# A change to a kernel

A Trainium2 kernel in Tile. Each change is traced through the code before it is run; then its result is given, and at the end why.

## The inputs

From the reference program:

~~~python
D_MODEL = 1024
BATCH = 1
SEQ = 512
DEPTH = 1
CHUNK = 64
POOL_WIDTH = D_MODEL // 2
POOL_GROUPS = 4
POOL_GROUP_DIM = POOL_WIDTH // POOL_GROUPS
POOL_WINDOWS = (2, 4, 8, 16)
CONV_WIDTH = D_MODEL // 2
CONV_K = 31
D_FF = 4 * D_MODEL
IN_COLS = POOL_WIDTH + 2 * CONV_WIDTH + 2 * D_MODEL
EPS = 1e-6
DEPTH_2 = 2
N_A_LAYERS = DEPTH_2 // 2
N_B_LAYERS = DEPTH_2 - N_A_LAYERS
A_HEADS = 8
A_DK = 128
A_DV = 128
A_CONV = 4
A_CHUNK = 64
A_QK = A_HEADS * A_DK
A_V = A_HEADS * A_DV
A_IN = 2 * A_QK + 2 * A_V + 2 * A_HEADS
B_HEADS = 16
B_KV_HEADS = 4
B_GROUP = B_HEADS // B_KV_HEADS
B_DH = 64
B_WINDOW = 128
B_BLOCK = 128
FFN_DIM = 2816
FFN_CONV = 3
_drawn_inputs = setup_inputs
def setup_inputs(seed=0):
    out = dict(first_inputs(seed))
    for name, value in second_inputs(seed + 1).items():
        if name != "x":
            out[name + "_2"] = value
    return out
def setup_inputs(seed=0):
    import zlib
    import numpy as np
    out = dict(_drawn_inputs(seed))
    spreads = {}
    factors = {'conv_ln_b': 5.376,
     'a_onorm_2': 3.128,
     'kv_norm_2': 4.917,
     'kv_b_2': 5.575,
     'b_norm_2': 8.0,
     'b_b_q_2': 8.0,
     'b_b_o_2': 14.699,
     'f_conv_b_2': 4.492,
     'b_sinks_2': 8.0}
    for name, (base, spread) in spreads.items():
        noise = np.random.default_rng([zlib.crc32(name.encode()), seed]).standard_normal(out[name].shape)
        drawn = base * np.exp(spread * noise) if base else spread * noise
        out[name] = __import__('jax').numpy.asarray(drawn.astype(out[name].dtype))
    for name, factor in factors.items():
        out[name] = (out[name] * factor).astype(out[name].dtype)
    return out
~~~

## The kernel

This version passes the check below. Parts that the changes do not touch are left out, as marked.

~~~python
from contextlib import ExitStack
from itertools import chain, islice
import numpy as np
import concourse.bass as bass
import concourse.tile as tile
from concourse import mybir
from concourse._compat import with_exitstack
F32 = mybir.dt.float32
F32R = mybir.dt.float32r
I32 = mybir.dt.int32
AF = mybir.ActivationFunctionType
ALU = mybir.AluOpType
PSUM = bass.MemoryType.PSUM
P = 128
S = 512
D = 1024
NT = D // P
NB = S // P
EPS = 1e-6
CONV_K = 31
WINDOWS = (2, 4, 8, 16)
FH = 2816
NH = FH // P
HEADS = 8
NEG = -1.0e30
def _stream(w, order=None):
    k, m = w.shape[0] // P, w.shape[1] // P
    t = w.reshape(k, P, m, P).transpose(2, 0, 1, 3)
    if order is not None:
        t = t[np.asarray(order)]
    t = t.reshape(k * m // 8, 8, P, P).transpose(0, 2, 1, 3)
    return np.ascontiguousarray(t.reshape(k * m // 8, P, 8 * P))
def _col(v):
    return v.reshape(-1, P).T
def _taps(w):
    k, c = w.shape
    return w.reshape(k, c // P, P).transpose(2, 1, 0).reshape(P, -1)
EARLY = 12
W_IN_ORDER = [c for j in range(4) for c in (4 + j, 8 + j)] + [
    c for j in range(8) for c in (12 + j, 20 + j)]
W_IN_ORDER[8 + EARLY:8 + EARLY] = range(4)
A_IN_ORDER = [c for h in range(8) for c in (8 + h, h, 16 + h)] + list(range(24, 32))
F_UP_ORDER = [c for j in range(NH) for c in (j, NH + j)]
HALVES = slice(0, S // 2), slice(S // 2, S)
SPLIT = 24
AHEAD = 5
VECS = {}
TAIL = (1.0, 1.4, 2.0, 3.0)
STAGES = ("mixer1", "mlp1", "delta", "ffn0", "attn", "ffn1", "final")
def _pack(i):
    f = {k: np.asarray(v) for k, v in i.items()}
    vecs = {
        "g_mix_pre": _col(f["norm_mix_pre"][0]),
# ... lines 54 to 78 left out
    for k, v in vecs.items():
        VECS[k] = (o, v.shape[1])
        o += v.shape[1]
    a = {"vecs": np.ascontiguousarray(np.concatenate(list(vecs.values()), axis=1))}
    a["xT"] = np.ascontiguousarray(f["x"][0].T.reshape(NT, P, S))
    a["w_in"] = _stream(f["w_in"][0], W_IN_ORDER)
    a["pool_w"] = np.ascontiguousarray(f["pool_w"][0].transpose(1, 0, 2).reshape(P, 4 * P))
    a["w_pool_out"] = _stream(f["w_pool_out"][0])
    a["w_conv_out"] = _stream(f["w_conv_out"][0])
# ... lines 88 to 91 left out
    a["w_down1"] = _stream(wd[2048:])
    cnt = np.zeros((P, 64), np.float32)
    for g, w in enumerate(WINDOWS):
        cnt[:, g * 16:g * 16 + w] = 1.0 / np.arange(1, w + 1, dtype=np.float32)
    a["cnt"] = cnt
    a["ident"] = np.eye(P, dtype=np.float32)
    w = f["a_w_in_2"][0]
    a["a_w_in"] = _stream(w[:, :4096], A_IN_ORDER)
    ba = np.zeros((D, P), np.float32)
    ba[:, :16] = w[:, 4096:]
    a["a_w_ba"] = _stream(ba)
    a["a_rows"] = np.ascontiguousarray(np.broadcast_to(
        np.concatenate([f["a_A_log_2"][0], f["a_dt_bias_2"][0]])[None], (P, 16)))
    a["a_w_out"] = _stream(f["a_w_out_2"][0])
    for n in range(2):
        a[f"f_up{n}"] = _stream(f["f_w_up_2"][n], F_UP_ORDER)
        a[f"f_down{n}"] = _stream(f["f_w_down_2"][n])
    a["kw"] = _stream(f["kv_w_2"][:, :256])
    a["vw"] = np.ascontiguousarray(f["kv_w_2"][:, 256:].reshape(2, 4, P, 256).transpose(0, 2, 1, 3).reshape(2, P, 1024))
    a["vb"] = np.ascontiguousarray(np.broadcast_to(f["kv_b_2"][None, 256:], (P, 256)))
    a["wq"] = _stream(_qperm(f["b_w_q_2"][0]))
    a["wo"] = _stream(np.ascontiguousarray(_qperm(f["b_w_o_2"][0].T).T))
    so = _qperm(np.repeat(f["b_sinks_2"][0], 64))[::64]
    a["sinks"] = np.ascontiguousarray(np.broadcast_to(so[None], (P, 16)))
    dist = np.arange(P)[:, None] + P - np.arange(2 * P)[None, :]
    a["dist"] = np.where((dist >= 0) & (dist < P), -dist, NEG).astype(np.float32)
    i = np.arange(P)
    a["tri"] = (i[:, None] <= i[None, :]).astype(np.float32)
    a["negtri"] = np.where(i[:, None] <= i[None, :], 0.0, NEG).astype(np.float32)
    lev = [(((i[:, None] // (2 * s)) == (i[None, :] // (2 * s))) & ((i[:, None] // s) % 2 == 1)
            & ((i[None, :] // s) % 2 == 0)) for s in (1, 2, 4, 8, 16, 32, 64)]
    lev[0] = lev[0].T
    a["levels"] = np.ascontiguousarray(-np.stack(lev, axis=1).reshape(P, 7 * P).astype(np.float32))
    return a
def _qperm(w):
    idx = []
    for base in (0, 8):
        for j in range(4):
            for h in (base + j, base + 4 + j):
                idx.extend(range(h * 64, h * 64 + 64))
    return w[..., np.asarray(idx)]
class OutProj:
    LEAD = 3
    def __init__(self, net, src, xs, done):
        self.net, self.xs, self.done, self.k = net, xs, done, 0
        self.st = net.stream(src, NT)
        self.ps = None
    def head(self, upto):
        if self.ps is None:
            self.ps = [self.net.acc() for _ in range(self.LEAD)]
        while self.k < upto:
            for m, ps in enumerate(self.ps):
                self.net.mm3(ps, self.st(m, self.k), self.xs[self.k], self.k == 0, self.k == NT - 1)
                yield
            self.k += 1
    def rest(self):
        for _ in self.head(NT):
            pass
        for m, ps in enumerate(self.ps):
            self.done(m, ps)
        for m in range(self.LEAD, NT):
            self.done(m, self.net.lin(self.st, m, self.xs))
class Net:
    def __init__(self, ctx, tc, a, out, stages):
        self.tc, self.nc, self.a, self.out, self.stages = tc, tc.nc, a, out, stages
        e = ctx.enter_context
        self.cp = e(tc.tile_pool(name="cp", bufs=1))
        self.wp = e(tc.tile_pool(name="wp", bufs=3))
        self.xp = e(tc.tile_pool(name="xp", bufs=NT))
        self.hp = e(tc.tile_pool(name="hp", bufs=44))
        self.ctx = ctx
        self.tp = e(tc.tile_pool(name="tp", bufs=6))
        self.sp = e(tc.tile_pool(name="sp", bufs=12))
        self.n = 0
        self.carry = self.begun = None
        self.lead = 3
        self.marks = [0]
        self.slot = 0
    def name(self, s):
        self.n += 1
        return f"{s}{self.n}"
    def const(self, src, dt=F32):
        t = self.cp.tile(list(src.shape), dt, name=self.name("c"))
        self.nc.sync.dma_start(out=t, in_=src)
        return t
    def hconst(self, src):
        t = self.hid()[:, :src.shape[1]]
        self.nc.sync.dma_start(out=t, in_=src)
        return t
    def hid(self, dt=F32):
        return self.hp.tile([P, S], dt, tag="hid", name=self.name("h"))
    def tmp(self, dt=F32):
        return self.tp.tile([P, S], dt, tag="tmp", name=self.name("t"))
    def small(self, w=NB):
        return self.sp.tile([P, w], F32, tag="sm", name=self.name("s"))
    def acc(self):
        return self.ps.tile([P, S], F32, tag="mm", name=self.name("m"))
    def aux(self):
        return self.pa.tile([P, S], F32, tag="aux", name=self.name("a"))
    def vec(self, name, j=0):
        o, _ = VECS[name]
        return self.vecs[:, o + j:o + j + 1]
    def weights(self, src, cols=8 * P):
        nc = self.nc
        raw = self.wp.tile([P, 8 * P], F32, tag="wr", name=self.name("wr"), bufs=3)[:, :cols]
        wh = self.wp.tile([P, 8 * P], F32R, tag="wh", name=self.name("wh"))[:, :cols]
        wl = self.wp.tile([P, 8 * P], F32R, tag="wl", name=self.name("wl"))[:, :cols]
        p = self.tc.cur_priority
        self.marks.append(p)
        with self.tc.high_priority(offset=p - self.marks[max(0, len(self.marks) - self.lead)]):
            nc.sync.dma_start(out=raw, in_=src)
            nc.scalar.copy(out=wh, in_=raw)
            nc.vector.tensor_tensor(out=wl, in0=raw, in1=wh.bitcast(F32), op=ALU.subtract)
        return wh, wl
    def later(self, step):
        p = self.tc.cur_priority
        self.slot = max(self.slot, p) + step
        return self.tc.high_priority(offset=p - self.slot)
    def stream(self, src, kt):
        units = {}
        def block(m, k):
            b = m * kt + k
            u, o = divmod(b, 8)
            if u not in units:
                units[u] = self.weights(src[u])
            wh, wl = units[u]
            return wh[:, o * P:(o + 1) * P], wl[:, o * P:(o + 1) * P]
        return block
    def mm3(self, ps, w, x, start, stop):
        nc = self.nc
        nc.tensor.matmul(ps, lhsT=w[0], rhs=x[0], start=start, stop=False)
        nc.tensor.matmul(ps, lhsT=w[0], rhs=x[1], start=False, stop=False)
        nc.tensor.matmul(ps, lhsT=w[1], rhs=x[0], start=False, stop=stop)
    def lin_steps(self, st, m, xs, done):
        ps = self.acc()
        n = len(xs)
        for k in range(n):
            self.mm3(ps, st(m, k), xs[k], k == 0, k == n - 1)
            if k == n - 1:
                done(ps)
            yield
    def lin(self, st, m, xs):
        got = []
        for _ in self.lin_steps(st, m, xs, got.append):
            pass
        return got[0]
    @staticmethod
    def weave(*jobs):
        jobs = [[g, n, 0] for g, n in jobs]
        while jobs:
            j = min(jobs, key=lambda t: (t[2] + 0.5) / t[1])
            j[2] += 1
            if next(j[0], jobs) is jobs:
                jobs.remove(j)
    def split(self, src, hi, lo, scale=None):
        nc = self.nc
        if scale is None:
            nc.scalar.copy(out=hi, in_=src)
            nc.vector.tensor_tensor(out=lo, in0=src, in1=hi.bitcast(F32), op=ALU.subtract)
        else:
            nc.scalar.activation(out=hi, in_=src, func=AF.Copy, scale=scale)
            nc.vector.scalar_tensor_tensor(out=lo, in0=src, scalar=scale, in1=hi.bitcast(F32),
                                           op0=ALU.mult, op1=ALU.subtract)
        return hi, lo
    def xsplit(self, k, src, scale):
        hi = self.xp.tile([P, S], F32R, tag="xh", name=self.name("xh"))
        lo = self.xp.tile([P, S], F32R, tag="xl", name=self.name("xl"))
        return self.split(src, hi, lo, scale)
    def hsplit(self, src, scale=None):
        return self.split(src, self.hid(F32R), self.hid(F32R), scale)
# ... lines 262 to 266 left out
        for _ in range(3):
# ... lines 268 to 277 left out
    def colsum(self, x):
        ps = self.aux()
        for b in range(NB):
            self.nc.tensor.matmul(ps[:, b:b + 1], lhsT=x[:, b * P:(b + 1) * P], rhs=self.ones[:, 0:1],
                                  start=True, stop=True)
        return ps[:, :NB]
    def bcast(self, y, copy=True):
# ... lines 285 to 289 left out
        ps = self.aux()
        nc.tensor.matmul(ps, lhsT=self.ones, rhs=dg, start=True, stop=True)
        if not copy:
            return ps
        R = self.tp.tile([P, S], F32, tag="R", name=self.name("R"), bufs=2)
        nc.scalar.copy(out=R, in_=ps)
        return R
    def sumsq(self, acc, src):
        nc = self.nc
        if acc is None:
            acc = self.tp.tile([P, S], F32, tag="sq", name=self.name("sq"), bufs=2)
            nc.scalar.activation(out=acc, in_=src, func=AF.Square)
            return acc
        t = self.tmp()
        nc.scalar.activation(out=t, in_=src, func=AF.Square)
        nc.vector.tensor_tensor(out=acc, in0=acc, in1=t, op=ALU.add)
        return acc
    def rms(self, acc, n, copy=True):
        v = self.small()
        self.nc.vector.tensor_scalar(out=v, in0=self.colsum(acc), scalar1=1.0 / n, scalar2=EPS,
                                     op0=ALU.mult, op1=ALU.add)
        y = self.rsqrt(v)
        return y, self.bcast(y, copy)
    def setup(self):
# ... lines 314 to 316 left out
        for k in range(NT):
            t = self.cp.tile([P, S], F32, name=f"x{k}")
            nc.sync.dma_start(out=t, in_=a["xT"][k])
            self.x.append(t)
        self.ident = self.const(a["ident"])
        self.cnt = self.const(a["cnt"])
        self.ones = self.cp.tile([P, P], F32, name="ones")
        nc.gpsimd.memset(self.ones, 1.0)
        self.mean = self.cp.tile([P, P], F32, name="mean")
        nc.gpsimd.memset(self.mean, 1.0 / S)
    def prenorm(self, gain):
        sq, xs = None, []
        for k in range(NT):
            xs.append(self.xsplit(k, self.x[k], self.vec(gain, k)))
        for k in range(NT):
            sq = self.sumsq(sq, self.x[k])
        return xs, self.rms(sq, D)
# ... lines 334 to 336 left out
        ps = {}
        def step(m, k, c):
            key = m, c.start if m == mixed else 0
            if key not in ps:
                ps[key] = self.acc()
            x = xs[k]
            self.mm3(ps[key][:, c], st(m, k), (x[0][:, c], x[1][:, c]), k == 0, k == kt - 1)
            if k == kt - 1:
                done(m, ps[key], c)
# ... lines 346 to 352 left out
    def fold(self, sq, src, c, first):
        nc = self.nc
        if first:
            nc.scalar.activation(out=sq[:, c], in_=src, func=AF.Square)
            return
        t = self.tmp()
        nc.scalar.activation(out=t[:, c], in_=src, func=AF.Square)
        nc.vector.tensor_tensor(out=sq[:, c], in0=sq[:, c], in1=t[:, c], op=ALU.add)
    def half_rms(self, sq, i):
        nc = self.nc
        ps, h = self.aux(), S // 2
# ... lines 364 to 375 left out
    def begin(self, gain, heads=()):
# ... lines 377 to 382 left out
        R = []
# ... lines 384 to 387 left out
        xs = [(self.xp.tile([P, S], F32R, tag="xh", name=self.name("xh")),
               self.xp.tile([P, S], F32R, tag="xl", name=self.name("xl"))) for _ in range(NT)] if gain else []
# ... lines 390 to 405 left out
    def mixer1(self):
        nc, a = self.nc, self.a
        xs, (_, R) = self.prenorm("g_mix_pre")
# ... lines 409 to 427 left out
        def gate(j):
            pg = self.lin(st, 8 + j + (4 if j >= EARLY else 0), xs)
            t = self.hid()
            nc.vector.tensor_tensor(out=t, in0=pg, in1=R, op=ALU.mult)
            nc.scalar.activation(out=t, in_=t, func=AF.Sigmoid)
            gates.append(t)
# ... lines 434 to 436 left out
        for g, w in enumerate(WINDOWS):
# ... lines 438 to 448 left out
            nc.vector.tensor_tensor(out=m[:, :w], in0=m[:, :w], in1=u[:, :w], op=ALU.subtract)
            pooled.append(self.hsplit(m))
        for j in range(EARLY, 16):
            gate(j)
        wh, wl = self.weights(a["pool_w"], 4 * P)
        mixed = []
        for g in range(4):
            ps = self.acc()
            self.mm3(ps, (wh[:, g * P:(g + 1) * P], wl[:, g * P:(g + 1) * P]), pooled[g], True, True)
            mixed.append(self.hsplit(ps, self.vec("pool_scale", g)))
        M = self.aux()
        for j, c in enumerate(conv):
            nc.tensor.matmul(M, lhsT=self.mean, rhs=c, start=j == 0, stop=j == 3)
        sq = None
        for c in conv:
            nc.vector.tensor_tensor(out=c, in0=c, in1=M, op=ALU.subtract)
            sq = self.sumsq(sq, c)
        _, R2 = self.rms(sq, S)
        act = []
        for j, c in enumerate(conv):
            nc.vector.tensor_tensor(out=c, in0=c, in1=R2, op=ALU.mult)
            nc.scalar.activation(out=c, in_=c, func=AF.Silu, scale=self.vec("ln_g", j), bias=self.vec("ln_b", j))
            act.append(self.hsplit(c))
        st = self.stream(a["w_pool_out"], 4)
        for j in range(NT):
# ... lines 474 to 477 left out
        for j in range(NT):
# ... lines 479 to 481 left out
            nc.vector.tensor_tensor(out=t, in0=t, in1=gates[2 * j], op=ALU.add)
            merged.append(self.hsplit(t))
        st = self.stream(a["w_o"], NT)
        sq = self.tp.tile([P, S], F32, tag="sq", name=self.name("sq"), bufs=2)
        ys = [self.hid() for _ in range(NT)]
        def done(m, ps, c):
            self.fold(sq, ps[:, c], c, m == 0)
            nc.scalar.activation(out=ys[m][:, c], in_=ps[:, c], func=AF.Copy, scale=self.vec("g_mix_post", m))
        self.carry = self.lin_split(st, NT, merged, done), sq, ys
    def mlp1(self):
        nc, a = self.nc, self.a
        st = self.stream(a["w_up"], NT)
        xs, (_, R), pss = self.begin("g_mlp_pre", [(st, m) for m in range(3)])
        part = [None] * NT
        for half in range(2):
            hs = []
            for j in range(16 * half, 16 * half + 16):
                ps = pss[j] if j < len(pss) else self.lin(st, j, xs)
                q, s = self.tmp(), self.tmp()
                nc.vector.tensor_tensor(out=q, in0=ps, in1=R, op=ALU.mult)
                nc.vector.scalar_tensor_tensor(out=s, in0=q, scalar=0.0, in1=q, op0=ALU.max, op1=ALU.mult)
                hs.append(self.hsplit(s))
            sd = self.stream(a[f"w_down{half}"], 16)
            if half == 0:
                for j in range(NT):
                    ps = self.lin(sd, j, hs)
                    part[j] = self.hid()
                    nc.scalar.copy(out=part[j], in_=ps)
        sq = self.tp.tile([P, S], F32, tag="sq", name=self.name("sq"), bufs=2)
        def done(m, ps, c):
            t = part[m][:, c]
            nc.vector.tensor_tensor(out=t, in0=ps[:, c], in1=t, op=ALU.add)
            self.fold(sq, t, c, m == 0)
            nc.scalar.activation(out=t, in_=t, func=AF.Copy, scale=self.vec("g_mlp_post", m))
# ... lines 516 to 518 left out
    def sized(self, w, tag, bufs, dt=F32):
        return self.sp.tile([P, w], dt, tag=tag, name=self.name(tag), bufs=bufs)
    def conv4(self, ps, R, c, u=None):
        nc = self.nc
        y, out = self.tmp(), self.hid()
        w = [self.vec("a_conv", c * 4 + t) for t in range(4)]
        if u is None:
            u = self.tmp()
            nc.vector.tensor_tensor(out=u, in0=ps, in1=R, op=ALU.mult)
        nc.scalar.activation(out=y, in_=u, func=AF.Copy, scale=w[3])
        for d in range(1, 4):
            nc.vector.scalar_tensor_tensor(out=y[:, d:], in0=u[:, :S - d], scalar=w[3 - d], in1=y[:, d:],
                                           op0=ALU.mult, op1=ALU.add)
        nc.scalar.activation(out=out, in_=y, func=AF.Silu)
        return out
    def blk(self, t, b):
        return t[:, b * P:(b + 1) * P]
    def transpose4(self, src):
        ps = self.aux()
        for b in range(NB):
            self.nc.tensor.transpose(self.blk(ps, b), self.blk(src, b), self.ident)
        return ps
    def flip(self, out, src):
        t = self.tmp()
        self.nc.vector.transpose(out=t, in_=src.bitcast(F32))
        self.nc.scalar.copy(out=out, in_=t)
    def mm4(self, lhs, rhs, k=slice(0, P), m=slice(0, P), n=slice(0, P)):
        ps = self.aux()
        o = slice(0, m.stop - m.start)
        for b in range(NB):
            self.nc.tensor.matmul(self.blk(ps, b)[o, n], lhsT=self.blk(lhs, b)[k, m], rhs=self.blk(rhs, b)[k, n],
                                  start=True, stop=True)
        return ps
    def rep(self, t):
        return t.unsqueeze(1).to_broadcast([P, NB, t.shape[1]])
    def v4(self, t):
        return t[:, :S].rearrange("p (b c) -> p b c", c=P)
    def delta_scalars(self, ps, y):
        nc, a = self.nc, self.a
        V, A = nc.vector, nc.scalar
        col = lambda n: self.cp.tile([P, NB, n], F32, name=self.name("d"))
        ba, gb = col(16), col(16)
        for b in range(NB):
            V.tensor_scalar(out=ba[:, b, :], in0=ps[:, b * 16:(b + 1) * 16], scalar1=y[:, b:b + 1], scalar2=None,
                            op0=ALU.mult)
        beta = gb[:, :, 8:16]
        t = col(8)
        V.tensor_scalar(out=t, in0=ba[:, :, 0:8], scalar1=-1.0, scalar2=80.0, op0=ALU.mult, op1=ALU.min)
        A.activation(out=t, in_=t, func=AF.Exp)
        V.tensor_scalar(out=t, in0=t, scalar1=1.0, scalar2=None, op0=ALU.add)
        V.reciprocal(out=beta, in_=t)
        rows = self.const(a["a_rows"])
        na = self.cp.tile([P, 8], F32, name="na")
        A.activation(out=na, in_=rows[:, 0:8], func=AF.Exp)
        z, e, u, c, sp = col(8), col(8), col(8), col(8), col(8)
        V.tensor_tensor(out=z, in0=ba[:, :, 8:16], in1=self.rep(rows[:, 8:16]), op=ALU.add)
        A.activation(out=e, in_=z, func=AF.Abs)
        A.activation(out=e, in_=e, func=AF.Exp, scale=-1.0)
        V.tensor_scalar(out=u, in0=e, scalar1=1.0, scalar2=None, op0=ALU.add)
        V.scalar_tensor_tensor(out=c, in0=u, scalar=-1.0, in1=e, op0=ALU.add, op1=ALU.subtract)
        V.reciprocal(out=sp, in_=u)
        V.tensor_tensor(out=c, in0=c, in1=sp, op=ALU.mult)
        A.activation(out=u, in_=u, func=AF.Ln)
        V.scalar_tensor_tensor(out=sp, in0=z, scalar=0.0, in1=u, op0=ALU.max, op1=ALU.add)
        V.tensor_tensor(out=sp, in0=sp, in1=c, op=ALU.subtract)
        g = col(8)
        V.scalar_tensor_tensor(out=g, in0=sp, scalar=-1.0, in1=self.rep(na), op0=ALU.mult, op1=ALU.mult)
        ps = self.aux()
        g32 = g.rearrange("p b c -> p (b c)")
        nc.tensor.matmul(ps[:, 0:32], lhsT=self.tri, rhs=g32, start=True, stop=True)
        nc.tensor.matmul(ps[:, 32:64], lhsT=self.ones, rhs=g32, start=True, stop=True)
        gc = gb[:, :, 0:8]
        V.tensor_copy(out=gc, in_=ps[:, 0:32].rearrange("p (b c) -> p b c", c=8))
        egc, ekl, egl, nbe = col(8), col(8), col(8), col(8)
        gl = ps[:, 32:64].rearrange("p (b c) -> p b c", c=8)
        A.activation(out=egl, in_=gl, func=AF.Exp)
        A.activation(out=egc, in_=gc, func=AF.Exp)
        V.tensor_tensor(out=ekl, in0=gl, in1=gc, op=ALU.subtract)
        A.activation(out=ekl, in_=ekl, func=AF.Exp)
        omb = col(8)
        V.tensor_scalar(out=omb, in0=beta, scalar1=-1.0, scalar2=1.0, op0=ALU.mult, op1=ALU.add)
        V.scalar_tensor_tensor(out=nbe, in0=beta, scalar=-1.0, in1=egc, op0=ALU.mult, op1=ALU.mult)
        rows = []
        for i in range(2):
            pr = self.aux()
            for b in range(NB):
                nc.tensor.transpose(pr[0:8, b * P:(b + 1) * P], gb[:, b, 8 * i:8 * i + 8], self.ident)
            rows.append(self.split(pr[0:8, :], self.hid(F32R)[0:8, :], self.hid(F32R)[0:8, :]))
        sel = self.cp.tile([8, 8, P], F32R, name="sel")
        V.tensor_copy(out=sel, in_=self.ident[0:8, 0:8].unsqueeze(2).to_broadcast([8, 8, P]))
        ngc = col(8)
        V.tensor_scalar(out=ngc, in0=gc, scalar1=-1.0, scalar2=None, op0=ALU.mult)
        self.d = dict(ngc=ngc, beta=beta, egc=egc, ekl=ekl, egl=egl, nbe=nbe, omb=omb, rows=rows, sel=sel)
    def spread(self, i, h, mask=None):
        ps = self.aux()
        for j, r in enumerate(self.d["rows"][i]):
            self.nc.tensor.matmul(ps, lhsT=self.d["sel"][:, h, :], rhs=r, start=j == 0,
                                  stop=j == 1 and mask is None)
        if mask is not None:
            self.nc.tensor.matmul(ps, lhsT=self.identr, rhs=mask, start=False, stop=True)
        return ps
    def decay(self, h):
        pg = self.spread(0, h, self.negtri)
        E = self.hid()
        for b in range(NB):
            self.nc.scalar.activation(out=self.blk(E, b), in_=self.blk(pg, b), func=AF.Exp,
                                      bias=self.d["ngc"][:, b, h:h + 1])
        return E
    def delta_fill(self, st, xs, R, start):
        for u in range(start, 3 * HEADS):
            yield from self.lin_steps(st, u, xs, lambda ps, u=u: self.projected(u, ps, R))
        yield from self.delta_gate(st, range(HEADS), xs, R)
    def projected(self, u, ps, R, scaled=None):
        h, i = divmod(u, 3)
        self.heads[h]["kqv"[i]] = self.conv4(ps, R, (8, 0, 16)[i] + h, scaled)
    def delta_a(self, h):
        nc, d, s = self.nc, self.d, self.heads[h]
        V, A = nc.vector, nc.scalar
        E = self.E[h]
        ss, junk = self.small(8), self.tmp()
        pk = self.transpose4(s["k"])
        for b in range(NB):
            A.activation(out=self.blk(junk, b), in_=self.blk(pk, b), func=AF.Square, accum_out=ss[:, b:b + 1])
        yield
        pq = self.transpose4(s["q"])
        for b in range(NB):
            A.activation(out=self.blk(junk, b), in_=self.blk(pq, b), func=AF.Square, accum_out=ss[:, 4 + b:5 + b])
        yield
        v = self.small(8)
        V.tensor_scalar(out=v, in0=ss, scalar1=EPS, scalar2=None, op0=ALU.add)
        r = self.rsqrt(v, nc.gpsimd)
        kh = self.hid()
        for b in range(NB):
            A.activation(out=self.blk(kh, b), in_=self.blk(pk, b), func=AF.Copy, scale=r[:, b:b + 1])
        pb = self.spread(1, h)
        E2 = self.hid()
        V.tensor_tensor(out=E2, in0=E, in1=pb, op=ALU.mult)
        yield
        pv = self.transpose4(s["v"])
        vb = self.hid()
        for b in range(NB):
            A.activation(out=self.blk(vb, b), in_=self.blk(pv, b), func=AF.Copy, scale=d["beta"][:, b, h:h + 1])
        yield
        khT = self.hid()
        A.copy(out=khT, in_=self.transpose4(kh))
        yield
        LT, AT = E2, E
        V.tensor_tensor(out=LT, in0=self.mm4(khT, khT), in1=E2, op=ALU.mult)
        LTr = self.hid(F32R)
        A.copy(out=LTr, in_=LT)
        TT, t = self.hid(F32R), self.tmp()
        V.tensor_tensor(out=self.v4(t), in0=self.v4(LT), in1=self.rep(self.lev[0]), op=ALU.mult)
        V.tensor_tensor(out=self.v4(TT), in0=self.v4(t), in1=self.rep(self.ident), op=ALU.add)
        yield
        V.tensor_tensor(out=AT, in0=self.mm4(khT, s["q"]), in1=E, op=ALU.mult)
        kd, kbg = self.hid(), self.hid()
        for b in range(NB):
            A.activation(out=self.blk(kd, b), in_=self.blk(kh, b), func=AF.Copy, scale=d["ekl"][:, b, h:h + 1])
            A.activation(out=self.blk(kbg, b), in_=self.blk(kh, b), func=AF.Copy, scale=d["nbe"][:, b, h:h + 1])
        yield
        T = self.hid(F32R)
        self.flip(T, TT)
        self.heads[h] = dict(LT=LT, LTr=LTr, AT=AT, TT=TT, T=T, kbg=kbg, kd=kd, vb=vb, q=s["q"], rq=r[:, 4:8])
    def delta_b(self, h):
        nc, d, s = self.nc, self.d, self.heads[h]
        V, A = nc.vector, nc.scalar
        LT, LTr, T, TT = s["LT"], s["LTr"], s["T"], s["TT"]
        for l in range(1, 5):
            M = self.tmp(F32R)
            V.tensor_tensor(out=self.v4(M), in0=self.v4(self.mm4(LTr, T)), in1=self.rep(self.lev[l]), op=ALU.mult)
            yield
            V.tensor_tensor(out=T, in0=self.mm4(TT, M), in1=T.bitcast(F32), op=ALU.add)
            self.flip(TT, T)
            yield
    def delta_b2(self, h):
        nc, d, s = self.nc, self.d, self.heads[h]
        V, A = nc.vector, nc.scalar
        LT, LTr, T, TT = s["LT"], s["LTr"], s["T"], s["TT"]
        M = self.zero[h % 2]
        m4, T4, TT4 = self.v4(M), self.v4(T), self.v4(TT)
        p1 = self.v4(self.mm4(LTr, T, m=slice(32, P)))
        for c in (0, 64):
            A.mul(m4[c + 32:c + 64, :, c:c + 32], p1[c:c + 32, :, c:c + 32], -1.0)
        yield
        p2, p3 = self.v4(self.mm4(TT, M, m=slice(32, P))), self.v4(self.mm4(M, TT, m=slice(0, 96)))
        for c in (0, 64):
            A.copy(out=T4[c + 32:c + 64, :, c:c + 32], in_=p2[c:c + 32, :, c:c + 32])
        for c in (0, 64):
            V.tensor_copy(out=TT4[c:c + 32, :, c + 32:c + 64], in_=p3[c:c + 32, :, c + 32:c + 64])
        yield
        M = self.tmp(F32R)
        m4 = self.v4(M)
        top, bot = slice(0, 64), slice(64, P)
        p1 = self.mm4(LTr, T, k=top, m=bot, n=top)
        A.mul(m4[bot, :, top], self.v4(p1)[top, :, top], -1.0)
        yield
        p2, p3 = self.mm4(TT, M, k=bot, m=bot, n=top), self.mm4(M, TT, k=bot, m=top, n=bot)
        A.copy(out=T4[bot, :, top], in_=self.v4(p2)[top, :, top])
        V.tensor_copy(out=TT4[top, :, bot], in_=self.v4(p3)[top, :, bot])
        yield
        G = self.hid()
        p = self.mm4(LT, T.bitcast(F32))
        for b in range(NB):
            V.scalar_tensor_tensor(out=self.blk(G, b), in0=self.blk(T, b).bitcast(F32),
                                   scalar=d["omb"][:, b, h:h + 1], in1=self.blk(p, b), op0=ALU.mult, op1=ALU.add)
        yield
        U = self.hid()
        V.scalar_tensor_tensor(out=U, in0=TT.bitcast(F32), scalar=2.0, in1=self.mm4(G, TT.bitcast(F32)),
                               op0=ALU.mult, op1=ALU.subtract)
        yield
        nk = self.hid()
        A.copy(out=nk, in_=self.mm4(s["kbg"], U))
        yield
        self.heads[h] = dict(TT=U, AT=s["AT"], nk=nk, vb=s["vb"], kd=s["kd"], q=s["q"], rq=s["rq"])
    def delta_c(self, h):
        nc, d, s = self.nc, self.d, self.heads[h]
        V, A = nc.vector, nc.scalar
        O = self.hid()
        state = None
        for n in range(NB):
            B = lambda t: self.blk(s[t], n)
            p = self.aux()
            nc.tensor.matmul(p[:, 0:P], lhsT=B("TT"), rhs=B("vb"), start=True, stop=n == 0)
            if n:
                nc.tensor.matmul(p[:, 0:P], lhsT=B("nk"), rhs=state, start=False, stop=True)
            vn = self.sized(P, "vn", 3)
            A.copy(out=vn, in_=p[:, 0:P])
            yield
            if n:
                nc.tensor.matmul(p[:, P:2 * P], lhsT=B("q"), rhs=state, start=True, stop=True)
            if n < NB - 1:
                nc.tensor.matmul(p[:, 3 * P:], lhsT=B("kd"), rhs=vn, start=True, stop=True)
            nc.tensor.matmul(p[:, 2 * P:3 * P], lhsT=B("AT"), rhs=vn, start=True, stop=True)
            if n < NB - 1:
                new = self.sized(P, "state", 3)
                if n:
                    V.scalar_tensor_tensor(out=new, in0=state, scalar=d["egl"][:, n, h:h + 1], in1=p[:, 3 * P:],
                                           op0=ALU.mult, op1=ALU.add)
                else:
                    V.tensor_copy(out=new, in_=p[:, 3 * P:])
                state = new
            o = self.blk(O, n)
            A.copy(out=o, in_=p[:, 2 * P:3 * P])
            if n:
                V.scalar_tensor_tensor(out=o, in0=p[:, P:2 * P], scalar=d["egc"][:, n, h:h + 1], in1=o,
                                       op0=ALU.mult, op1=ALU.add)
            yield
        so, c, t, junk = self.small(), self.small(), self.small(), self.tmp()
        for b in range(NB):
            A.activation(out=self.blk(junk, b), in_=self.blk(O, b), func=AF.Square, accum_out=so[:, b:b + 1])
        V.tensor_scalar(out=c, in0=s["rq"], scalar1=P ** -0.5, scalar2=None, op0=ALU.mult)
        V.tensor_tensor(out=t, in0=c, in1=c, op=ALU.mult)
        V.tensor_tensor(out=t, in0=t, in1=so, op=ALU.mult)
        V.tensor_scalar(out=t, in0=t, scalar1=1.0 / P, scalar2=EPS, op0=ALU.mult, op1=ALU.add)
        r = self.rsqrt(t)
        V.tensor_tensor(out=r, in0=r, in1=c, op=ALU.mult)
        for b in range(NB):
            V.tensor_scalar(out=self.blk(O, b), in0=self.blk(O, b), scalar1=r[:, b:b + 1], scalar2=None, op0=ALU.mult)
        yield
        yield
        oT = self.hid()
        A.copy(out=oT, in_=self.transpose4(O))
        yield
        self.heads[h] = oT
    def delta_gate(self, st, hs, xs, R):
        nc = self.nc
        for h in hs:
            def done(ps, h=h):
                g, t = self.tmp(), self.hid()
                nc.vector.tensor_tensor(out=g, in0=ps, in1=R, op=ALU.mult)
                nc.scalar.activation(out=t, in_=g, func=AF.Silu)
                self.gates[h] = t
            yield from self.lin_steps(st, 24 + h, xs, done)
    def delta_begin(self):
        nc, a = self.nc, self.a
        A = nc.scalar
        st = self.stream(a["a_w_in"], NT)
        xs, (y, R), pss = self.begin("a_norm", [(self.stream(a["a_w_ba"], NT), 0), (st, 0), (st, 1)])
        bar = self.hid()
        A.copy(out=bar[0:16, :], in_=pss[0][0:16, :])
        ps = self.aux()
        for b in range(NB):
            nc.tensor.transpose(ps[:, b * 16:(b + 1) * 16], bar[0:16, b * P:(b + 1) * P], self.ident[0:16, 0:16])
        pss += [self.lin(st, u, xs) for u in range(2, AHEAD)]
        us = [self.hid() for _ in range(AHEAD)]
        for u, p in zip(us, pss[1:]):
            nc.vector.tensor_tensor(out=u, in0=p, in1=R, op=ALU.mult)
        self.tri = self.const(a["tri"])
        lv = [self.hconst(a["levels"][:, :512]), self.hconst(a["levels"][:, 512:])]
        self.lev = [self.blk(lv[i // 4], i % 4) for i in range(7)]
        self.identr = self.cp.tile([P, P], F32R, name="identr")
        A.copy(out=self.identr, in_=self.ident)
        self.negtri = self.hid(F32R)
        t = self.hconst(a["negtri"])
        for b in range(NB):
            A.copy(out=self.blk(self.negtri, b), in_=t)
        self.delta_scalars(ps, y)
        self.E = [self.decay(h) for h in range(HEADS)]
        self.heads = [{} for _ in range(HEADS)]
        for u in range(AHEAD):
            self.projected(u, None, R, us[u])
        self.begun = st, xs, R
    def delta(self):
        nc, a = self.nc, self.a
        V, A = nc.vector, nc.scalar
        if self.begun is None:
            self.delta_begin()
        st, xs, R = self.begun
        self.zero = [self.hid(F32R) for _ in range(2)]
        zero = self.hid()
        nc.gpsimd.memset(zero, 0.0)
        for t in self.zero:
            A.copy(out=t, in_=zero)
        self.gates = [None] * HEADS
        os = [None] * HEADS
        def gated(h):
            t = self.gates[h]
            V.tensor_tensor(out=t, in0=t, in1=self.heads[h], op=ALU.mult)
            os[h] = self.hsplit(t, self.vec("a_onorm"))
        def done(j, ps):
            V.tensor_tensor(out=self.x[j], in0=ps, in1=self.x[j], op=ALU.add)
        out = OutProj(self, a["a_w_out"], os, done)
        stages = (self.delta_a, 8), (self.delta_b, 8), (self.delta_b2, 7), (self.delta_c, 11)
        fill = self.delta_fill(st, xs, R, AHEAD)
        for i in range(1, HEADS):
            self.weave((islice(fill, 24), 24),
                       *((f(i - 1 - j), n) for j, (f, n) in enumerate(stages) if i > j))
        tails = []
        for j in range(4):
            h = HEADS - 1 - j
            rest = stages[j:]
            tails.append((chain(*(f(h) for f, _ in rest)), sum(n for _, n in rest) * TAIL[j]))
        def rest():
            yield from fill
            for h in range(4):
                gated(h)
            yield from out.head(4)
            gated(4)
            yield from out.head(5)
            gated(5)
            yield from out.head(6)
# ... lines 860 to 863 left out
    def ffn(self, i):
        nc, a = self.nc, self.a
        V, A = nc.vector, nc.scalar
        xs, (_, R) = self.prenorm(f"f_norm{i}")
        st = self.stream(a[f"f_up{i}"], NT)
        hs = []
        def conv3(ps, c, tag):
            u, y = self.tmp(), self.tmp()
            w = [self.vec(f"f_conv{i}", 3 * c + t) for t in range(3)]
            V.tensor_tensor(out=u, in0=ps, in1=R, op=ALU.mult)
            A.activation(out=y, in_=u, func=AF.Identity, scale=w[2], bias=self.vec(f"f_b{i}", c))
            for d in range(1, 3):
                V.scalar_tensor_tensor(out=y[:, d:], in0=u[:, :S - d], scalar=w[2 - d], in1=y[:, d:],
                                       op0=ALU.mult, op1=ALU.add)
            return y
        for j in range(NH):
# ... lines 880 to 882 left out
            V.tensor_tensor(out=u, in0=u, in1=g, op=ALU.mult)
            hs.append(self.hsplit(u))
        st = self.stream(a[f"f_down{i}"], NH)
        for j in range(NT):
            ps = self.lin(st, j, hs)
            V.tensor_tensor(out=self.x[j], in0=ps, in1=self.x[j], op=ALU.add)
    def attn(self):
        nc, a = self.nc, self.a
        V, A, T = nc.vector, nc.scalar, nc.tensor
# ... lines 892 to 895 left out
        for j in range(2):
# ... lines 897 to 899 left out
            A.activation(out=t, in_=t, func=AF.Identity, bias=self.vec("kv_bk", j))
            kT.append(t)
        vb = self.hconst(a["vb"])
        sinks = self.hconst(a["sinks"])
        dist = self.hconst(a["dist"])
        vw = [self.weights(a["vw"][i]) for i in range(2)]
        v = []
        for b in range(NB):
            ps = self.acc()[:, :256]
            for k in range(NT):
                w = [t[:, (k % 4) * 256:(k % 4 + 1) * 256] for t in vw[k // 4]]
                x0, x1 = self.blk(kx[k][0], b), self.blk(kx[k][1], b)
                T.matmul(ps, lhsT=x0, rhs=w[0], start=k == 0, stop=False)
                T.matmul(ps, lhsT=x0, rhs=w[1], start=False, stop=False)
                T.matmul(ps, lhsT=x1, rhs=w[0], start=False, stop=k == NT - 1)
            t = self.hid()[:, :256]
            V.scalar_tensor_tensor(out=t, in0=ps, scalar=y[:, b:b + 1], in1=vb, op0=ALU.mult, op1=ALU.add)
            v.append(t)
        bias = []
        for i in range(8):
            t = self.hid()
            for hh in range(2):
                h = 8 * (i // 4) + (i % 4) + 4 * hh
                A.activation(out=t[:, hh * 256:(hh + 1) * 256], in_=dist, func=AF.Copy,
                             scale=float(np.float32(2.0 ** (-8.0 * (h + 1) / 16))))
            bias.append(t)
        st = self.stream(a["wq"], NT)
        self.pairs = [None] * NT
        os = [None] * NT
        def done(j, ps):
            V.scalar_tensor_tensor(out=self.x[j], in0=ps, scalar=self.vec("bo", j), in1=self.x[j],
                                   op0=ALU.add, op1=ALU.add)
# ... lines 932 to 944 left out
    def attn_q(self, st, j, xs, R):
        V = self.nc.vector
        def done(ps):
            q = self.hid()
            V.tensor_tensor(out=q, in0=ps, in1=R, op=ALU.mult)
            V.tensor_scalar(out=q, in0=q, scalar1=self.vec("bq", j), scalar2=0.125, op0=ALU.add, op1=ALU.mult)
            self.pairs[j] = q
        return self.lin_steps(st, j, xs, done)
    def attn_a(self, j, kt, bias, sinks):
        nc, q = self.nc, self.pairs[j]
        V, A, T = nc.vector, nc.scalar, nc.tensor
# ... lines 956 to 975 left out
        m4, e4 = (t.rearrange("p (b c) -> p b c", c=2) for t in (m, es))
        V.tensor_tensor(out=m4, in0=m4, in1=sk, op=ALU.max)
        V.tensor_tensor(out=e4, in0=sk, in1=m4, op=ALU.subtract)
        V.tensor_scalar(out=m, in0=m, scalar1=-1.0, scalar2=None, op0=ALU.mult)
        A.activation(out=es, in_=es, func=AF.Exp)
# ... lines 981 to 988 left out
        V.tensor_tensor(out=den, in0=den, in1=es, op=ALU.add)
        V.reciprocal(out=den, in_=den)
        yield
        self.pairs[j] = (s, den)
    def attn_b(self, j, v, os):
        nc = self.nc
        V, A, T = nc.vector, nc.scalar, nc.tensor
# ... lines 996 to 1017 left out
        O = self.hid()
        V.tensor_tensor(out=O.rearrange("p (i c) -> p i c", c=64), in0=po.rearrange("p (i c) -> p i c", c=64),
                        in1=den.unsqueeze(2).to_broadcast([P, 8, 64]), op=ALU.mult)
# ... lines 1021 to 1023 left out
    def ffn0(self):
        self.ffn(0)
    def ffn1(self):
        self.ffn(1)
    def final(self):
        nc = self.nc
        sq = None
        for k in range(NT):
            sq = self.sumsq(sq, self.x[k])
        _, R = self.rms(sq, D)
        for k in range(NT):
            nc.vector.scalar_tensor_tensor(out=self.x[k], in0=self.x[k], scalar=self.vec("final", k), in1=R,
                                           op0=ALU.mult, op1=ALU.mult)
    def finish(self):
        for k in range(NT):
            self.nc.sync.dma_start(out=self.out[k], in_=self.x[k])
    def run(self):
        self.setup()
        for group in (("mixer1", "mlp1"), ("delta",), ("ffn0",), ("attn",), ("ffn1", "final")):
# ... lines 1043 to 1046 left out
            pool = self.tc.tile_pool
# ... lines 1048 to 1054 left out
@with_exitstack
def net(ctx: ExitStack, tc: tile.TileContext, a, out, stages=STAGES):
    Net(ctx, tc, a, out, stages).run()
def kernel(**inputs):
# ... lines 1059 to 1063 left out
    for name, v in packed.items():
        arrays["in_" + name] = v
        aps[name] = nc.dram_tensor("in_" + name, v.shape, mybir.dt.from_np(v.dtype), kind="ExternalInput").ap()
    out = nc.dram_tensor("out_0", (NT, P, S), F32, kind="ExternalOutput").ap()
# ... lines 1068 to 1073 left out
~~~

## The check

Each version is built for the chip and then run in the instruction-level simulator with its race detector on. The run must end, and the outputs must be finite and agree with the reference within bounds. A version can fail by a data race, a semaphore race, a deadlock, NaN or inf, wrong values, a read of memory that it has not written, or a refusal by the build. The simulator fills memory that was never written with NaN and refuses most reads of bytes that still belong to an earlier tile. Tile gives a tile its slot at its first write; tiles of one tag take their slots in the order in which the code first writes them, while other ready work may be reordered; a deadlock over slots is found when the kernel is built. The race detector takes semaphore waits and drains, with what follows from them, as order. Queue order serves between TensorE's matmuls and transposes, except in the row-tile case below; on another engine it does not order a compute instruction's write after an earlier compute instruction's read, whatever the distance. It also counts as data races, when nothing orders them, two engines on one PSUM bank and 32-partition quadrant, reads included; two matmuls from different row tiles of one tiling mode into one bank and quadrant; and two Pool instructions in which different Q7 cores both read or both write the same 16 partitions, the cores being counted from each operand's start partition. A wait on an engine's compute instruction covers its earlier compute instructions. Most reads of SBUF or PSUM bytes last written under another tensor's name are refused, padding included.

## Change 1, to the kernel above

~~~diff
--- before.py
+++ after.py
@@ -16,6 +16,7 @@
 D = 1024
 NT = D // P
 NB = S // P
+Q = 32
 EPS = 1e-6
 CONV_K = 31
 WINDOWS = (2, 4, 8, 16)
@@ -119,9 +120,10 @@
     a["tri"] = (i[:, None] <= i[None, :]).astype(np.float32)
     a["negtri"] = np.where(i[:, None] <= i[None, :], 0.0, NEG).astype(np.float32)
     lev = [(((i[:, None] // (2 * s)) == (i[None, :] // (2 * s))) & ((i[:, None] // s) % 2 == 1)
-            & ((i[None, :] // s) % 2 == 0)) for s in (1, 2, 4, 8, 16, 32, 64)]
-    lev[0] = lev[0].T
-    a["levels"] = np.ascontiguousarray(-np.stack(lev, axis=1).reshape(P, 7 * P).astype(np.float32))
+            & ((i[None, :] // s) % 2 == 0)) for s in (1, 2, 4, 8, 16)]
+    lev = [-t.astype(np.float32) for t in [lev[0].T] + lev[1:]] + [np.eye(P, dtype=np.float32)]
+    a["levels"] = np.ascontiguousarray(np.concatenate(
+        [np.concatenate([t[q:q + Q, q:q + Q] for q in range(0, P, Q)]) for t in lev], axis=1))
     return a
 def _qperm(w):
     idx = []
@@ -158,7 +160,7 @@
         self.cp = e(tc.tile_pool(name="cp", bufs=1))
         self.wp = e(tc.tile_pool(name="wp", bufs=3))
         self.xp = e(tc.tile_pool(name="xp", bufs=NT))
-        self.hp = e(tc.tile_pool(name="hp", bufs=44))
+        self.hp = e(tc.tile_pool(name="hp", bufs=42))
         self.ctx = ctx
         self.tp = e(tc.tile_pool(name="tp", bufs=6))
         self.sp = e(tc.tile_pool(name="sp", bufs=12))
@@ -538,10 +540,28 @@
         for b in range(NB):
             self.nc.tensor.transpose(self.blk(ps, b), self.blk(src, b), self.ident)
         return ps
-    def flip(self, out, src):
-        t = self.tmp()
+    def c4(self, t):
+        return t[:, :P].rearrange("p (b c) -> p b c", c=Q)
+    def quads(self):
+        for q in range(0, P, Q):
+            yield slice(q, q + Q)
+    def expand(self, out, src):
+        for i, q in enumerate(self.quads()):
+            o, t = self.v4(out)[q, :, q], self.c4(src)[q]
+            if i % 2:
+                self.nc.scalar.copy(out=o, in_=t)
+            else:
+                self.nc.vector.tensor_copy(out=o, in_=t)
+    def flip(self, src):
+        t = self.sized(P, "cm", 6)
         self.nc.vector.transpose(out=t, in_=src.bitcast(F32))
-        self.nc.scalar.copy(out=out, in_=t)
+        return t
+    def mmc(self, lhs, rhs):
+        ps = self.aux()
+        for b in range(NB):
+            c = slice(b * Q, (b + 1) * Q)
+            self.nc.tensor.matmul(ps[:, c], lhsT=self.blk(lhs, b), rhs=rhs[:, c], start=True, stop=True)
+        return self.c4(ps)
     def mm4(self, lhs, rhs, k=slice(0, P), m=slice(0, P), n=slice(0, P)):
         ps = self.aux()
         o = slice(0, m.stop - m.start)
@@ -549,8 +569,8 @@
             self.nc.tensor.matmul(self.blk(ps, b)[o, n], lhsT=self.blk(lhs, b)[k, m], rhs=self.blk(rhs, b)[k, n],
                                   start=True, stop=True)
         return ps
-    def rep(self, t):
-        return t.unsqueeze(1).to_broadcast([P, NB, t.shape[1]])
+    def rep(self, t, p=slice(0, P)):
+        return t[p].unsqueeze(1).to_broadcast([p.stop - p.start, NB, t.shape[1]])
     def v4(self, t):
         return t[:, :S].rearrange("p (b c) -> p b c", c=P)
     def delta_scalars(self, ps, y):
@@ -666,9 +686,12 @@
         V.tensor_tensor(out=LT, in0=self.mm4(khT, khT), in1=E2, op=ALU.mult)
         LTr = self.hid(F32R)
         A.copy(out=LTr, in_=LT)
-        TT, t = self.hid(F32R), self.tmp()
-        V.tensor_tensor(out=self.v4(t), in0=self.v4(LT), in1=self.rep(self.lev[0]), op=ALU.mult)
-        V.tensor_tensor(out=self.v4(TT), in0=self.v4(t), in1=self.rep(self.ident), op=ALU.add)
+        LD, TD = (t[h % 2] for t in self.diag[:2])
+        C, T = self.sized(P, "cm", 6), self.sized(P, "Tc", 3, F32R)
+        for q in self.quads():
+            A.copy(out=self.v4(LD)[q, :, q], in_=self.v4(LT)[q, :, q])
+            V.tensor_tensor(out=self.c4(C)[q], in0=self.v4(LT)[q, :, q], in1=self.rep(self.lev[0], q), op=ALU.mult)
+        V.tensor_tensor(out=self.c4(C), in0=self.c4(C), in1=self.rep(self.lev[5]), op=ALU.add)
         yield
         V.tensor_tensor(out=AT, in0=self.mm4(khT, s["q"]), in1=E, op=ALU.mult)
         kd, kbg = self.hid(), self.hid()
@@ -676,35 +699,49 @@
             A.activation(out=self.blk(kd, b), in_=self.blk(kh, b), func=AF.Copy, scale=d["ekl"][:, b, h:h + 1])
             A.activation(out=self.blk(kbg, b), in_=self.blk(kh, b), func=AF.Copy, scale=d["nbe"][:, b, h:h + 1])
         yield
-        T = self.hid(F32R)
-        self.flip(T, TT)
-        self.heads[h] = dict(LT=LT, LTr=LTr, AT=AT, TT=TT, T=T, kbg=kbg, kd=kd, vb=vb, q=s["q"], rq=r[:, 4:8])
+        self.expand(TD, C)
+        A.copy(out=T, in_=self.flip(C))
+        self.heads[h] = dict(LT=LT, LTr=LTr, AT=AT, T=T, kbg=kbg, kd=kd, vb=vb, q=s["q"], rq=r[:, 4:8])
     def delta_b(self, h):
         nc, d, s = self.nc, self.d, self.heads[h]
         V, A = nc.vector, nc.scalar
-        LT, LTr, T, TT = s["LT"], s["LTr"], s["T"], s["TT"]
+        T, (LD, TD, TL, TTL) = s["T"], (t[h % 2] for t in self.diag)
         for l in range(1, 5):
-            M = self.tmp(F32R)
-            V.tensor_tensor(out=self.v4(M), in0=self.v4(self.mm4(LTr, T)), in1=self.rep(self.lev[l]), op=ALU.mult)
+            M = self.sized(P, "cm", 6, F32R)
+            V.tensor_tensor(out=self.c4(M), in0=self.mmc(LD, T), in1=self.rep(self.lev[l]), op=ALU.mult)
             yield
-            V.tensor_tensor(out=T, in0=self.mm4(TT, M), in1=T.bitcast(F32), op=ALU.add)
-            self.flip(TT, T)
+            V.tensor_tensor(out=self.c4(T), in0=self.mmc(TD, M), in1=self.c4(T).bitcast(F32), op=ALU.add)
+            self.expand(TTL if l == 4 else TD, self.flip(T))
             yield
+        self.expand(TL, T.bitcast(F32))
     def delta_b2(self, h):
         nc, d, s = self.nc, self.d, self.heads[h]
         V, A = nc.vector, nc.scalar
-        LT, LTr, T, TT = s["LT"], s["LTr"], s["T"], s["TT"]
-        M = self.zero[h % 2]
-        m4, T4, TT4 = self.v4(M), self.v4(T), self.v4(TT)
-        p1 = self.v4(self.mm4(LTr, T, m=slice(32, P)))
-        for c in (0, 64):
-            A.mul(m4[c + 32:c + 64, :, c:c + 32], p1[c:c + 32, :, c:c + 32], -1.0)
-        yield
-        p2, p3 = self.v4(self.mm4(TT, M, m=slice(32, P))), self.v4(self.mm4(M, TT, m=slice(0, 96)))
-        for c in (0, 64):
-            A.copy(out=T4[c + 32:c + 64, :, c:c + 32], in_=p2[c:c + 32, :, c:c + 32])
-        for c in (0, 64):
-            V.tensor_copy(out=TT4[c:c + 32, :, c + 32:c + 64], in_=p3[c:c + 32, :, c + 32:c + 64])
+        LT, LTr = s["LT"], s["LTr"]
+        T, TT = (t[h % 2] for t in self.diag[2:])
+        T4, TT4, L4 = self.v4(T), self.v4(TT), self.v4(LTr)
+        M = self.sized(P, "cm", 6, F32R)
+        m4 = self.c4(M)
+        pairs = [(slice(c, c + Q), slice(c + Q, c + 2 * Q)) for c in (0, 64)]
+        def small(f):
+            ps = self.aux()
+            o = []
+            for i in range(2):
+                t = self.c4(ps[:, i * P:])
+                for b in range(NB):
+                    lhs, rhs = f(*pairs[i], b)
+                    nc.tensor.matmul(t[0:Q, b], lhsT=lhs, rhs=rhs, start=True, stop=True)
+                o.append(t[0:Q])
+            return o
+        for (lo, hi), p in zip(pairs, small(lambda lo, hi, b: (L4[lo, b, hi], T4[lo, b, lo]))):
+            A.mul(m4[hi], p, -1.0)
+        yield
+        p2 = small(lambda lo, hi, b: (TT4[hi, b, hi], m4[hi, b]))
+        p3 = small(lambda lo, hi, b: (m4[hi, b], TT4[hi, b, hi]))
+        for (lo, hi), p in zip(pairs, p2):
+            A.copy(out=T4[hi, :, lo], in_=p)
+        for (lo, hi), p in zip(pairs, p3):
+            V.tensor_copy(out=TT4[lo, :, hi], in_=p)
         yield
         M = self.tmp(F32R)
         m4 = self.v4(M)
@@ -804,8 +841,8 @@
         for u, p in zip(us, pss[1:]):
             nc.vector.tensor_tensor(out=u, in0=p, in1=R, op=ALU.mult)
         self.tri = self.const(a["tri"])
-        lv = [self.hconst(a["levels"][:, :512]), self.hconst(a["levels"][:, 512:])]
-        self.lev = [self.blk(lv[i // 4], i % 4) for i in range(7)]
+        lv = self.hconst(a["levels"])
+        self.lev = [lv[:, i * Q:(i + 1) * Q] for i in range(6)]
         self.identr = self.cp.tile([P, P], F32R, name="identr")
         A.copy(out=self.identr, in_=self.ident)
         self.negtri = self.hid(F32R)
@@ -824,10 +861,10 @@
         if self.begun is None:
             self.delta_begin()
         st, xs, R = self.begun
-        self.zero = [self.hid(F32R) for _ in range(2)]
         zero = self.hid()
         nc.gpsimd.memset(zero, 0.0)
-        for t in self.zero:
+        self.diag = [[self.hid(F32R) for _ in range(2)] for _ in range(4)]
+        for t in chain(*self.diag):
             A.copy(out=t, in_=zero)
         self.gates = [None] * HEADS
         os = [None] * HEADS
~~~

### Trace

**Step 1. The hunks, in order.**
- `Q = 32` is a new constant.
- `levels` keeps five masks plus an identity. Each is compacted to its 32x32 diagonal blocks, giving [128, 192].
- `hp` goes from 44 to 42 slots of 2 KiB.
- New helpers are `c4`, `quads`, `expand` and `mmc`. `flip` now returns a "cm" tile (128 columns, 6 slots). `rep` takes a partition slice.
- `delta_a` fills `LD` and `TD` from `self.diag`, builds `C` ("cm") and `T` ("Tc", 3 slots, F32R).
- `delta_b` works on compact tiles and writes `TTL` and `TL` at its end.
- `delta_b2` replaces three `mm4` calls with `small`, which issues 32-row matmuls into one `aux` tile.
- `delta_begin` loads one levels tile instead of two.
- `delta` allocates eight zeroed `diag` tiles in place of two `zero` tiles.

**Step 2. Masks.** `lev` holds 5 + 1 arrays, and each concatenation of `t[q:q + Q, q:q + Q]` has shape [128, 32]. Six of them make 192 columns. `hconst` slices a 512-column tile to 192, and `lv[:, i * Q:(i + 1) * Q]` for i = 0..5 ends at 192. `lev[1]` to `lev[4]` are used in `delta_b` and `lev[5]` is the identity. The -1 factor is kept on the masks and not on the identity. The indices agree.

**Step 3. Compact layout.** `c4(t)` is [128, 4, 32]. For q = 32..64, `self.v4(LT)[q, :, q]` is [32, 4, 32], matching `c4(C)[q]` and `rep(self.lev[0], q)`. Both SBUF inputs start at the same partition, so each Vector instruction stays in one quadrant. `flip` transposes 32x32 blocks of a [128, 128] tile. Block (q, b) of the compact tile is diagonal block q of chunk b, so its transpose stays in place.

**Step 4. Is `mmc` the right product?** `LD` is zero off its diagonal blocks: `A.copy(out=t, in_=zero)` fills it first, and later writes touch only `[q, :, q]`. For b = 0 the matmul uses lhsT [128, 128] and rhs `T[:, 0:32]`, writing `ps[:, 0:32]`; b = 3 writes columns 96..127. A block-diagonal left operand times stacked 32-row blocks gives the four separate products. All 128 rows are used, so there is one row tile only.

**Step 5. Parity of `diag`.** In trip i the weave runs a(i-1), b(i-2), b2(i-3), c(i-4). At i = 4 these are a(3), b(2), b2(1), c(0). a(3) writes `LD[1]` and `TD[1]` while b(2) uses index 0. b(2) writes `TTL[0]` and `TL[0]` while b2(1) uses index 1. In the tails, b(7) and b2(5) share index 1. b(7) writes `TTL[1]` on its last trip, about 15 of 34 weighted steps in, while b2(5) ends at 7 of 18 x 2.0 = 36. The old readers are therefore written earlier in the code, and Tile tracks the write after read.

**Step 6. Stale off-diagonal blocks in `TL` and `TTL`.** Head h+2 finds head h's `[hi, :, lo]` and `[bot, :, top]` in `TL`, and its `[lo, :, hi]` and `[top, :, bot]` in `TTL`. `small` reads only `T4[lo, b, lo]` and `TT4[hi, b, hi]`, which are diagonal. The 64-row stage reads top-top or bot-bot, refreshed by `A.copy(out=T4[hi, :, lo], in_=p)` and its partner. The `G` product comes after `[bot, :, top]` is rewritten. Nothing stale is consumed.

**Step 7. Slots.** "cm" tiles live for one or two steps each: `C`, one flip, one `M`. "Tc" holds `T` from the end of a(h) to the end of b(h), at most about two heads against three slots. For `hp`, +6 `diag`, -1 levels and -2 per head in flight must fit in 42. Lines of `begin` and `weave` users are left out, so the total cannot be formed; no printed line shows a shortage.

**Step 8. `small` in `delta_b2`, run by hand.** `pairs` is [(0:32, 32:64), (64:96, 96:128)]. `ps = self.aux()` is one [128, 512] fp32 tile, 2 KiB per partition, so exactly one PSUM bank.
- i = 0, b = 0..3: `nc.tensor.matmul(t[0:Q, b], lhsT=lhs, rhs=rhs, ...)` with lhsT `L4[0:32, b, 32:64]` and rhs `T4[0:32, b, 0:32]`. The row tile starts at 0, and the output is partitions 0..31, columns 0..127.
- i = 1, b = 0..3: lhsT `L4[64:96, b, 96:128]` and rhs `T4[64:96, b, 64:96]`. The row tile starts at 64, and the output is again partitions 0..31, columns 128..255.

The operand and output shapes are legal: [32, 32] each, starting on 32-partition boundaries.

**Step 9. Does anything order i = 0, b = 3 before i = 1, b = 0?** The row of the array tile follows from where lhsT and rhs start in SBUF (the Trainium skill, "TensorE: Matmul & The Clock Gate"), so these are tiles (0, 0) and (64, 0) of one tiling mode. They run concurrently. Both write one bank in quadrant 0. The Trainium skill's "PSUM — Partial Sum Buffer" says different row tiles may not access the same bank at the same time and leaves the synchronisation to software; such a pair raised a collision or gave wrong sums. Disjoint columns do not help, since the hazard is by bank and quadrant.

Could Tile supply the wait? It gives two TensorE instructions queue order only. The readers `A.mul(m4[hi], p, -1.0)` come after `small` returns, so no evacuation lies between the two loops. A wait by the second group on `T4` or `L4` producers is a wait on Scalar or Vector, and those writes do not depend on the first group's matmuls.

**Step 10. The other calls.** `p2` uses rows 32..63 then 96..127, and `p3` the same, each into a single bank at partitions 0..31. Both repeat the fault. The removed code used, for example, `self.mm4(LTr, T, m=slice(32, P))` with all 128 rows, and the kept 64-row calls use one row tile per `aux` tile, so neither mixed row tiles in a bank.

**Step 11. Weighing.** Masks, parity, zero blocks and operand shapes hold. The slot budget of `hp` is the only open build-time question and has no line against it. The row-tile pair in `small` occurs for every head and in every schedule, because nothing printed separates the groups. The forecast is a data race reported at the first `delta_b2`, between matmuls from row tiles 0 and 64 into one PSUM bank and quadrant.

Verdict before the run: it fails with a data race (chance of passing: 4 in 100).

### Result

The version deadlocked.

~~~text
DeadlockException: Deadlock detected!
Tile h2051_11336 (needed by I-11338, InstTensorCopy from kernel.py::251) is waiting for a slot of tag 'hid' of pool 'hp' (bufs=42); all of that tag's slots are held by h1757_9656, h1758_9657, h1771_9736, h1772_9737, h1785_9816, h1786_9817, h1799_9896, h1800_9897, h1813_9976, h1814_9977, h1827_10056, h1828_10057, h1841_10136, h1842_10137, h1855_10216, h1856_10217, h1869_10296, h1870_10297, h1883_10376, h1884_10377, h1897_10456, h1898_10457, h1911_10536, h1912_10537, h1925_10616, h1926_10617, h1939_10696, h1940_10697, h1953_10776, h1954_10777, h1967_10856, h1968_10857, h1981_10936, h1982_10937,  [cut]
Tile wh2085_11618 (needed by I-11621, InstTensorCopy from kernel.py::205) is waiting for a slot of tag 'wh' of pool 'wp' (bufs=3); all of that tag's slots are held by wh2061_11402, wh2071_11494, wh2081_11586.
Tile wr2094_11709 (needed by I-11712, InstDMACopy from kernel.py::204) is waiting for a slot of tag 'wr' of pool 'wp' (bufs=3); all of that tag's slots are held by wr2084_11617, wr2087_11647, wr2091_11679.
If the tiles on a line above must be live at the same time, raise bufs= for their tag or give some of them another tag.
  line 1105, in kernel: with tile.TileContext(nc) as tc:
~~~

## Trying a fix

The first line has h2051 waiting for `hid`. Its printed holders are pairs 14 names apart from h1757 and h1758; the list is cut after h1982. Since 2051 - 1757 is 21 * 14, 21 pairs fill 42 slots and h2051 opens pair 22. These are `hs.append(self.hsplit(u))` in `ffn`: NH = 22 needs 44 slots before the down products read them. `bufs=42` set this off; the wh2085 and wr2094 lines follow from the stall. A repair must supply 44 slots without the 4 KiB costing space, since "cm" and "Tc" added 4.5 KiB. So the compact tiles borrow `tmp` and `hid` slots, restoring the passing kernel's total. The PSUM fault of steps 8 to 10 is also mended: `small` takes one `aux` tile per row tile.

~~~diff
--- before.py
+++ after.py
@@ -161,5 +161,5 @@
         self.wp = e(tc.tile_pool(name="wp", bufs=3))
         self.xp = e(tc.tile_pool(name="xp", bufs=NT))
-        self.hp = e(tc.tile_pool(name="hp", bufs=42))
+        self.hp = e(tc.tile_pool(name="hp", bufs=44))
         self.ctx = ctx
         self.tp = e(tc.tile_pool(name="tp", bufs=6))
@@ -554,5 +554,5 @@
                 self.nc.vector.tensor_copy(out=o, in_=t)
     def flip(self, src):
-        t = self.sized(P, "cm", 6)
+        t = self.tmp()[:, :P]
         self.nc.vector.transpose(out=t, in_=src.bitcast(F32))
         return t
@@ -688,5 +688,5 @@
         A.copy(out=LTr, in_=LT)
         LD, TD = (t[h % 2] for t in self.diag[:2])
-        C, T = self.sized(P, "cm", 6), self.sized(P, "Tc", 3, F32R)
+        C, T = self.tmp()[:, :P], self.hid(F32R)[:, :P]
         for q in self.quads():
             A.copy(out=self.v4(LD)[q, :, q], in_=self.v4(LT)[q, :, q])
@@ -708,5 +708,5 @@
         T, (LD, TD, TL, TTL) = s["T"], (t[h % 2] for t in self.diag)
         for l in range(1, 5):
-            M = self.sized(P, "cm", 6, F32R)
+            M = self.tmp(F32R)[:, :P]
             V.tensor_tensor(out=self.c4(M), in0=self.mmc(LD, T), in1=self.rep(self.lev[l]), op=ALU.mult)
             yield
@@ -721,17 +721,14 @@
         T, TT = (t[h % 2] for t in self.diag[2:])
         T4, TT4, L4 = self.v4(T), self.v4(TT), self.v4(LTr)
-        M = self.sized(P, "cm", 6, F32R)
+        M = self.tmp(F32R)[:, :P]
         m4 = self.c4(M)
         pairs = [(slice(c, c + Q), slice(c + Q, c + 2 * Q)) for c in (0, 64)]
         def small(f):
-            ps = self.aux()
-            o = []
             for i in range(2):
-                t = self.c4(ps[:, i * P:])
+                t = self.c4(self.aux())
                 for b in range(NB):
                     lhs, rhs = f(*pairs[i], b)
                     nc.tensor.matmul(t[0:Q, b], lhsT=lhs, rhs=rhs, start=True, stop=True)
-                o.append(t[0:Q])
-            return o
+                yield t[0:Q]
         for (lo, hi), p in zip(pairs, small(lambda lo, hi, b: (L4[lo, b, hi], T4[lo, b, lo]))):
             A.mul(m4[hi], p, -1.0)
~~~

All 22 pairs fit in 44 slots, and the space total equals the passing kernel's. Delta got through with 42 `hid` slots; at most two live `T` tiles use the other two. `tmp` peaks at about five of six: one per head in three stages, and two in `conv4`. `small` now yields each product before the next bank is taken, so `aux` demand stays low. A build refusal over 32-row operands or a hidden fault in left-out code remains possible. Chance of passing: 77 in 100.

The patched version passed the check.

The run confirms that 44 `hid` slots carry `ffn` and that the compact tiles build and run in borrowed slots; the patched version was not run on a chip. It cures the fault and keeps the compact arithmetic. The compact tiles give up their own tags, so they may wait with other `tmp` and `hid` users. No run tested the `small` hunks alone. The count of `tmp` in the try was too low: in `delta_a` the tile `C` and its `flip` are live together, and `delta_c` draws `junk` from `tmp` as well. The passing run shows that six slots cause no deadlock, not that the peak is five.

## Why change 1 failed

Tile can reuse a slot only after its tile's last use, so a tag needs as many slots as tiles that the code keeps live together. That rule comes from the message, the count from the code. With `bufs=44` the passing kernel met the demand of `ffn` exactly, with none to spare. `self.lin(st, j, hs)` reads every pair for each of eight outputs, so no pair is freed early.

On a chip. The build stops while the instructions are being ordered, so no program exists and nothing reaches a chip.

The trace in hindsight. Step 7 went wrong. It treated `hp` as a budget of the delta stage ("+6 `diag`, -1 levels and -2 per head"), and closed with "no printed line shows a shortage". Step 11 repeated this.

`hp` is made once in `Net.__init__` and serves every stage, so a smaller count had to be tested against every user of `hid`. The printed `NH`, `hs.append(self.hsplit(u))` and `self.lin(st, j, hs)` settle it without any omitted line.

Step 5 holds. `b2(5)` is past its seventh step at about 7/36 of the weave, well before `b(7)` reaches its last trip at about 15/34.

Steps 8 to 10 found two row tiles, at 0 and 64 in the first call of `small` and at 32 and 96 in the other two, writing one bank and quadrant. By the rule of the check and the Trainium skill's PSUM page that is a second fault. It was never reported, because the build stopped first. The patched version lacks it: `small` takes an `aux` tile for each `lo, hi` pair, and so for each row tile, and two live tiles never share a bank.

To carry over. When a change lowers `bufs` of a pool shared by several stages, count the tiles live together in every stage that draws on the tag, unedited ones included, before weighing hazards that only a built program can show.
